# A change to a kernel

A Trainium2 kernel in Tile. Each change is traced through the code before it is run; then its result is given, and at the end why.

## The inputs

From the reference program:

~~~python
D_MODEL = 1024
BATCH = 1
SEQ = 1024
DEPTH = 1
D_MIX = D_MODEL
HG_HEADS = 4
HG_DK = 128
HG_DV = 128
HG_WIDTH = HG_HEADS * HG_DV
HG_CHUNK = 64
SG_GROUPS = 4
SG_CH = 128
SG_WIDTH = SG_GROUPS * SG_CH
SG_CHUNK = 128
IN_COLS = 3 * HG_HEADS * HG_DK + HG_WIDTH + 2 * SG_WIDTH
SPLIT_POINTS = (HG_HEADS * HG_DK, 2 * HG_HEADS * HG_DK, 2 * HG_HEADS * HG_DK + HG_WIDTH,
                2 * HG_HEADS * HG_DK + 2 * HG_WIDTH)
MOE_GROUPS = 4
MOE_EXPERTS_PER_GROUP = 8
MOE_EXPERTS = MOE_GROUPS * MOE_EXPERTS_PER_GROUP
MOE_TOP_K = 2
MOE_HIDDEN = 512
MOE_BLOCK = 128
ALPHA = (2.0 * DEPTH) ** 0.25
BETA = (8.0 * DEPTH) ** -0.25
LN_EPS = 1e-5
RMS_EPS = 1e-6
kernel_name = "hymba_hgrn2_gmlp_hiermoe_deepnorm_adaln"
_first_inputs = setup_inputs
_narrow_inputs = setup_inputs
~~~

The reference program's inputs, by name, type and shape:

~~~text
x: float32 [1, 1024, 1024]
c: float32 [1, 1024]
w_ada: float32 [1, 1024, 6144]
b_ada: float32 [1, 6144]
w_in: float32 [1, 1024, 3072]
lb_logits: float32 [2, 512]
hg_norm_w: float32 [1, 128]
sg_ln_g: float32 [1, 512]
sg_ln_b: float32 [1, 512]
sg_w: float32 [1, 4, 128, 128]
sg_b: float32 [1, 4, 128]
w_out: float32 [1, 1024, 1024]
ln1_g: float32 [1, 1024]
ln1_b: float32 [1, 1024]
router_group_w: float32 [1, 1024, 4]
router_group_b: float32 [1, 4]
router_expert_w: float32 [1, 4, 1024, 8]
router_expert_b: float32 [1, 4, 8]
w_up: float32 [1, 32, 1024, 1024]
w_down: float32 [1, 32, 512, 1024]
ln2_g: float32 [1, 1024]
ln2_b: float32 [1, 1024]
~~~

## The kernel

This version passes the check below.

~~~python
from collections import deque
from contextlib import ExitStack
import concourse.bass as bass
import concourse.tile as tile
from concourse import mybir
from concourse.bass import ds
from concourse._compat import with_exitstack
F32 = mybir.dt.float32
F32R = mybir.dt.float32r
BF16 = mybir.dt.bfloat16
I32 = mybir.dt.int32
U32 = mybir.dt.uint32
U8 = mybir.dt.uint8
AF = mybir.ActivationFunctionType
OP = mybir.AluOpType
AX = mybir.AxisListType
PSUM = bass.MemoryType.PSUM
ALPHA = 2.0 ** 0.25
LN_EPS = 1e-5
RMS_EPS = 1e-6
P = 128
T = 1024
D = 1024
NH = 4
HALF = 512
NE = 32
RING = 26
NS = 6
LEAD = 3
COLS = [slice(0, 512), slice(512, 1024)]
@with_exitstack
def tile_hybrid_moe_layer(
    ctx: ExitStack, tc: tile.TileContext,
    x: bass.AP, c: bass.AP, w_ada: bass.AP, b_ada: bass.AP, w_in: bass.AP, lb_logits: bass.AP,
    hg_norm_w: bass.AP, sg_ln_g: bass.AP, sg_ln_b: bass.AP, sg_w: bass.AP, sg_b: bass.AP,
    w_out: bass.AP, ln1_g: bass.AP, ln1_b: bass.AP, rg_w: bass.AP, rg_b: bass.AP,
    re_w: bass.AP, re_b: bass.AP, w_up: bass.AP, w_down: bass.AP, ln2_g: bass.AP, ln2_b: bass.AP,
    out: bass.AP,
):
    nc = tc.nc
    V, S, G, PE = nc.vector, nc.scalar, nc.gpsimd, nc.tensor
    dram = ctx.enter_context(tc.tile_pool(name="dram", bufs=1, space=bass.MemoryType.DRAM))
    const = ctx.enter_context(tc.tile_pool(name="const", bufs=1))
    keep = ctx.enter_context(tc.tile_pool(name="keep", bufs=1))
    y0a, y0b, y1a, uu_, vn_ = (keep.tile([P, 2048], F32, name=n) for n in ("y0a", "y0b", "y1a", "uu", "vn"))
    mixer = ExitStack()
    p1 = mixer.enter_context(tc.tile_pool(name="p1", bufs=1, reuse_waits="tile"))
    proj = ExitStack()
    p2 = proj.enter_context(tc.tile_pool(name="p2", bufs=1, reuse_waits="tile"))
    ps = proj.enter_context(tc.tile_pool(name="ps", bufs=4, space=PSUM, reuse_waits="tile"))
    ctx.enter_context(tc.manual_schedule())
    pools = [ps]
    def acc():
        return pools[0].tile([P, 512], F32, name="acc")
    def sm(shape=(P, 512)):
        return pools[0].tile(list(shape), F32, name="sm")
    def cst(shape, dt, name):
        return const.tile(shape, dt, name=name)
    def halves(t):
        return [t[:, 0:1024], t[:, 1024:2048]]
    def row_bcast(ap, n):
        return bass.AP(tensor=ap.tensor, offset=ap.offset, ap=[[0, P], [1, n]])
    def load(dst, src):
        nc.sync.dma_start(dst, src)
    QP, KS, Fg, TL, Vv_, gs_ = (p1.tile([P, 2048], F32, name=n) for n in ("QP", "KS", "Fg", "TL", "Vv", "gs"))
    vec = [p1.tile([P, 1024], F32, name=f"vec{i}") for i in range(5)]
    wct = p1.tile([P, NH, P], F32, name="wct")
    sgc = p1.tile([P, NH, P], F32, name="sgc")
    g2p = cst([P, 1024], F32, "g2p")
    xf = x[0]
    wada, win, wout = w_ada[0], w_in[0], w_out[0]
    wup, wdown = w_up[0], w_down[0]
    h2d = dram.tile([T, D], F32, name="h2d")
    xad = dram.tile([T, D], F32, name="xad")
    yd = dram.tile([2 * T, D], F32, name="yd")
    small = uu_[0:40, 1536:1664]
    load(small[0:8], c[0].rearrange("(k p) -> k p", p=P))
    load(small[8:24], b_ada[0, 0:2048].rearrange("(g p) -> g p", p=P))
    load(small[24:32], lb_logits.rearrange("r (h p) -> (r h) p", p=P))
    load(small[32:36], sg_ln_g[0].rearrange("(g p) -> g p", p=P))
    load(small[36:40], sg_ln_b[0].rearrange("(g p) -> g p", p=P))
    xstage = [vec[0:4], halves(Fg) + halves(y0b)]
    adav = wada.rearrange("(k p) n -> p k n", p=P)
    def x_tile(half, k):
        return xstage[half][k // 2].rearrange("p (j i n) -> p j i n", j=2, i=4)[:, k % 2]
    def x_load(half, k):
        load(x_tile(half, k), xf[half * HALF:(half + 1) * HALF, k * P:(k + 1) * P].rearrange("(i p) n -> p i n", p=P))
    def ada1_tile(j):
        return (TL, Vv_, gs_, KS)[j % 4].rearrange("p (k a n) -> p k a n", k=8, a=2)
    def ada1_load(j):
        for a in range(2):
            load(ada1_tile(j)[:, :, a], adav[:, :, a * 1024 + j * P:a * 1024 + (j + 1) * P])
    wraw = [p2.tile([P, 2, 512], F32, name=f"wr{k}") for k in range(3)]
    Ab = [p2.tile([P, 4, P], F32, name=f"Ab{i}") for i in range(4)]
    KT = p2.tile([P, 4, P], F32, name="KT")
    St = [p2.tile([P, 4, P], F32, name=f"St{i}") for i in range(2)]
    sq = p2.tile([P, 4, P], F32, name="sq")
    ya = p2.tile([P, 4, P], F32, name="ya")
    gnw = p2.tile([P, P], F32, name="gnw")
    whi = [p2.tile([P, 2, 512], F32R, name=f"whi{k}") for k in range(2)]
    wlo = [p2.tile([P, 2, 512], F32R, name=f"wlo{k}") for k in range(2)]
    hTh = [p2.tile([P, 512], F32R, name=f"hTh{k}") for k in range(8)]
    hTl = [p2.tile([P, 512], F32R, name=f"hTl{k}") for k in range(8)]
    units = [(half, b, kc) for half in range(2) for b in (0, 1, 2, 3, 5, 4) for kc in range(4)]
    def w_load(u):
        if u < len(units):
            half, b, kc = units[u]
            load(wraw[u % 3], win[kc * 256:(kc + 1) * 256, b * 512:(b + 1) * 512].rearrange("(j p) n -> p j n", p=P))
    def w_split(u):
        if u < len(units):
            S.activation(whi[u % 2], wraw[u % 3], AF.Copy)
            (G if u % 3 == 2 or u < 3 else V).tensor_tensor(wlo[u % 2], wraw[u % 3], whi[u % 2], op=OP.subtract)
    for j in range(4):
        ada1_load(j)
        x_load(0, j)
        if j % 2:
            w_load(j // 2)
    jp = uu_[:, 0:P].bitcast(I32)
    G.iota(jp, pattern=[[1, P]], base=0, channel_multiplier=-1)
    ident = cst([P, P], F32, "ident")
    V.tensor_scalar(ident, jp, 0.0, None, op0=OP.is_equal)
    ones = cst([P, P], F32, "ones")
    V.memset(ones, 1.0)
    ptr = sm((P, 40))
    PE.transpose(ptr, small, ident[0:40, 0:40])
    sv = cst([P, 40], F32, "sv")
    V.tensor_copy(sv, ptr)
    cact = cst([P, 8], F32, "cact")
    S.activation(cact, sv[:, 0:8], AF.Silu)
    bias1 = sv[:, 8:24].rearrange("p (a k) -> p a k", a=2)
    V.tensor_scalar(bias1[:, 1], bias1[:, 1], 1.0, None, op0=OP.add)
    lng, lnb = sv[:, 32:36], sv[:, 36:40]
    ss = cst([P, 2, 8], F32, "ss")
    sh1, sc1 = ss[:, 0], ss[:, 1]
    def ada1_sum(j):
        w = ada1_tile(j)
        ac = y1a[:, 1024 * (j % 2):1024 * (j % 2) + 512].rearrange("p (c n) -> p c n", c=2)
        for k in range(8):
            wk = w[:, k].rearrange("p a n -> p (a n)")
            if k < 2:
                V.tensor_scalar(ac[:, k], wk, cact[:, k:k + 1], None, op0=OP.mult)
            else:
                V.scalar_tensor_tensor(ac[:, k % 2], wk, cact[:, k:k + 1], ac[:, k % 2], op0=OP.mult, op1=OP.add)
        return ac
    def ada1_turn(ac):
        p = sm((P, 2))
        for a in range(2):
            for k in range(2):
                PE.matmul(p[:, a:a + 1], ac[:, k, a * P:(a + 1) * P], ones[:, 0:1], start=k == 0, stop=k == 1)
        return p
    def h_turn(half, k):
        p = sm()
        for i in range(4):
            PE.transpose(p[:, i * P:(i + 1) * P], x_tile(half, k)[:, i], ident)
        return p
    htmp = [vec[4][:, sl] for sl in COLS]
    def h_hi(k, p):
        S.activation(hTh[k], p, AF.Identity, bias=sh1[:, k:k + 1], scale=sc1[:, k:k + 1])
        S.activation(htmp[k % 2], p, AF.Identity, bias=sh1[:, k:k + 1], scale=sc1[:, k:k + 1])
    def h_lo(k):
        V.tensor_tensor(hTl[k], htmp[k % 2], hTh[k], op=OP.subtract)
    def h_split(k, p):
        h_hi(k, p)
        h_lo(k)
    Vv, gs, vn, uu = (t.rearrange("p (c n) -> p c n", c=4) for t in (Vv_, gs_, vn_, uu_))
    yA = [y0a.rearrange("p (k t) -> p k t", k=4), y1a.rearrange("p (k t) -> p k t", k=4)]
    yB = [y0b.rearrange("p (k t) -> p k t", k=4), uu]
    t128 = cst([P, 16], F32, "t128")
    rms = cst([P, 8, 4], F32, "rms")
    lb = cst([P, 4], F32, "lb")
    oml = cst([P, 4], F32, "oml")
    masks = [cst([P, 64], U8, f"mask{lv}") for lv in range(7)]
    def chd(t):
        return t.rearrange("p (c h t) -> p c h t", c=4, h=4)
    def tl(lv, pair):
        if lv == 0:
            t, o, n = Fg, 0, 2048
        elif lv < 7:
            t, o, n = TL, 2048 - (4096 >> lv), 2048 >> lv
        else:
            t, o, n = t128, 0, 16
        return t[:, o + pair * (n // 2):o + (pair + 1) * (n // 2)]
    def diag(c4):
        p = sm((P, 4, P))
        for hd in range(4):
            PE.matmul(p[:, hd], chd(KS)[:, c4, hd], chd(QP)[:, c4, hd], start=True, stop=True)
        V.tensor_tensor(Ab[c4], p, ident[:, None, :].to_broadcast([P, 4, P]), op=OP.mult)
        if c4 % 2:
            sl = slice((c4 // 2) * 1024, (c4 // 2 + 1) * 1024)
            V.tensor_tensor(QP[:, sl], QP[:, sl], Fg[:, sl], op=OP.mult)
    def level(lv, c4):
        h = 1 << lv
        nb = 64 // h
        p = sm((P, 4, nb, h))
        for hd in range(4):
            PE.matmul(p[:, hd], chd(KS)[:, c4, hd],
                      chd(QP)[:, c4, hd].rearrange("p (b two i) -> p b two i", two=2, i=h)[:, :, 1, :],
                      start=True, stop=True)
        V.copy_predicated(Ab[c4].rearrange("p d (b two i) -> p d b two i", two=2, i=h)[:, :, :, 1, :],
                          masks[lv].rearrange("p (b i) -> p b i", i=h)[:, None].to_broadcast([P, 4, nb, h]), p)
        if c4 % 2:
            pr = c4 // 2
            sl = slice(pr * 1024, (pr + 1) * 1024)
            tv = tl(lv, pr).rearrange("p (b two) -> p b two", two=2)
            n2 = 512 >> lv
            qv = QP[:, sl].rearrange("p (b two i) -> p b two i", two=2, i=h)[:, :, 1, :]
            kv = KS[:, sl].rearrange("p (b two i) -> p b two i", two=2, i=h)[:, :, 0, :]
            V.tensor_tensor(qv, qv, tv[:, :, 0:1].to_broadcast([P, n2, h]), op=OP.mult)
            V.tensor_tensor(kv, kv, tv[:, :, 1:2].to_broadcast([P, n2, h]), op=OP.mult)
            V.tensor_tensor(tl(lv + 1, pr), tv[:, :, 0], tv[:, :, 1], op=OP.mult)
    def hgrn_items():
        items = [lambda c4=c4: diag(c4) for c4 in range(4)]
        for lv in range(7):
            items += [lambda lv=lv, c4=c4: level(lv, c4) for c4 in range(4)]
        return items
    def rooted(f):
        roots.add(f)
        return f
    roots = set()
    def out_items(half):
        def turn_k(c4):
            pk = sm((P, 4, P))
            for hd in range(4):
                PE.transpose(pk[:, hd], chd(KS)[:, c4, hd], ident)
            S.activation(KT, pk, AF.Copy)
        def mix(c4):
            cg = half * 4 + c4
            p = sm((P, 4, P))
            for hd in range(4):
                PE.matmul(p[:, hd], Ab[c4][:, hd], Vv[:, c4, hd * P:(hd + 1) * P], start=True, stop=cg == 0)
                if cg > 0:
                    PE.matmul(p[:, hd], chd(QP)[:, c4, hd], St[cg % 2][:, hd], start=False, stop=True)
            r = rms[:, cg]
            S.activation(ya, p, AF.Copy)
            S.activation(sq, p, AF.Square)
            V.tensor_reduce(r, sq, axis=AX.X, op=OP.add)
            V.tensor_scalar(r, r, 1.0 / P, RMS_EPS, op0=OP.mult, op1=OP.add)
            S.activation(r, r, AF.Sqrt)
        def state(c4):
            cg = half * 4 + c4
            pn = sm((P, 4, P))
            for hd in range(4):
                PE.matmul(pn[:, hd], KT[:, hd], Vv[:, c4, hd * P:(hd + 1) * P], start=True, stop=True)
            sn = St[(cg + 1) % 2]
            if cg == 0:
                V.tensor_copy(sn, pn)
            else:
                for hd in range(4):
                    V.scalar_tensor_tensor(sn[:, hd], St[cg % 2][:, hd], t128[:, c4 * 4 + hd:c4 * 4 + hd + 1],
                                           pn[:, hd], op0=OP.mult, op1=OP.add)
        def scale(c4):
            r = rms[:, half * 4 + c4]
            V.reciprocal(r, r)
            V.tensor_tensor(ya, ya, r[:, :, None].to_broadcast([P, 4, P]), op=OP.mult)
            V.tensor_tensor(ya, ya, gs[:, c4].rearrange("p (h v) -> p h v", h=4), op=OP.mult)
        def turn_y(c4):
            pt = sm((P, 4, P))
            for hd in range(4):
                PE.transpose(pt[:, hd], ya[:, hd], ident)
            S.activation(yA[half][:, :, c4 * P:(c4 + 1) * P], pt, AF.Copy)
        last = half == 1
        items = []
        for c4 in range(5):
            if c4:
                items.append(lambda c4=c4: scale(c4 - 1))
            if c4 < 4 and not (last and c4 == 3):
                items.append(lambda c4=c4: turn_k(c4))
            else:
                items.append(lambda: None)
            if c4:
                items.append(lambda c4=c4: turn_y(c4 - 1))
            if c4 < 4:
                items.append(rooted(lambda c4=c4: mix(c4)))
                if not (last and c4 == 3):
                    items.append(lambda c4=c4: state(c4))
                else:
                    items.append(lambda: None)
        return items
    vst = cst([P, 4, 6], F32, "vst")
    vmv = cst([P, 4, 2], F32, "vmv")
    def gmlp_norms():
        def stats():
            for i in range(4):
                V.bn_aggr(vmv[:, i], vst[:, i])
            sd = vmv[:, :, 1]
            V.tensor_scalar(sd, sd, LN_EPS, None, op0=OP.add)
            S.activation(sd, sd, AF.Sqrt)
        def norm():
            sd = vmv[:, :, 1]
            V.reciprocal(sd, sd)
            for i in range(4):
                V.tensor_scalar(vn[:, i], vn[:, i], vmv[:, i, 0:1], vmv[:, i, 1:2], op0=OP.subtract, op1=OP.mult)
        return [rooted(stats), norm]
    def gmlp_mixes(half):
        def mix(c4):
            p = sm((P, 4, P))
            for g in range(4):
                PE.matmul(p[:, g], vn[:, c4, g * P:(g + 1) * P], wct[:, g], start=True, stop=True)
            t = gs[:, c4 % 2].rearrange("p (h t) -> p h t", h=4)
            for g in range(4):
                V.scalar_tensor_tensor(t[:, g], p[:, g], lng[:, g:g + 1], sgc[:, g], op0=OP.mult, op1=OP.add)
            sl = slice(c4 * P, (c4 + 1) * P)
            G.tensor_tensor(yB[half][:, :, sl], t, uu[:, :, sl], op=OP.mult)
        return [lambda c4=c4: mix(c4) for c4 in range(4)]
    def ada2_load(i):
        k, j = divmod(i, 4)
        load(halves(y1a)[i % 2], wada[k * P:(k + 1) * P, 2048 + j * 1024:3072 + j * 1024])
    def ada2_step(i):
        k, j = divmod(i, 4)
        w = halves(y1a)[i % 2]
        if i < 4:
            S.activation(vec[j], w, AF.Copy, scale=cact[:, k:k + 1])
        elif j:
            S.activation(w, w, AF.Copy, scale=cact[:, k:k + 1])
            G.tensor_tensor(vec[j], vec[j], w, op=OP.add)
        else:
            V.scalar_tensor_tensor(vec[j], w, cact[:, k:k + 1], vec[j], op0=OP.mult, op1=OP.add)
        if i + 2 < 32:
            ada2_load(i + 2)
    def ada2_row(j):
        return halves(uu_)[j % 2][0:1, :]
    def ada2_row_load(j):
        load(ada2_row(j), b_ada[0:1, 2048 + j * 1024:3072 + j * 1024])
    def ada2_row_add(j):
        G.tensor_tensor(vec[j][0:1, :], vec[j][0:1, :], ada2_row(j), op=OP.add)
    g1p, vB, vA, vab, vag = vec
    def ada2_items():
        st = {}
        def bc(j):
            r = []
            for sl in COLS:
                p = sm()
                PE.matmul(p, ones, vec[j][:, sl], start=True, stop=True)
                r.append((p, sl))
            return r
        def a():
            load(vag, row_bcast(ln1_g, 1024))
            for p, sl in bc(3):
                S.activation(g2p[:, sl], p, AF.Identity, bias=1.0)
            load(vab, row_bcast(ln1_b, 1024))
        def b():
            for p, sl in bc(0):
                S.activation(g1p[:, sl], p, AF.Identity, bias=1.0)
        def c_():
            t = halves(y1a)[0]
            for p, sl in bc(2):
                V.scalar_tensor_tensor(t[:, sl], p, 1.0, vab[:, sl], op0=OP.add, op1=OP.mult)
                V.scalar_tensor_tensor(vA[:, sl], p, 1.0, vag[:, sl], op0=OP.add, op1=OP.mult)
        def d():
            t = halves(y1a)[0]
            for p, sl in bc(1):
                V.tensor_tensor(vB[:, sl], p, t[:, sl], op=OP.add)
            S.activation(vag, vag, AF.Copy, scale=ALPHA)
            S.activation(vab, vab, AF.Copy, scale=ALPHA)
        return [a, b, lambda: None, c_, d]
    before = cst([P, P], BF16, "before")
    ones_b = cst([P, P], BF16, "ones_b")
    iota = cst([P, 256], F32, "iota")
    pv = cst([P, 1], F32, "pv")
    aid1 = cst([P, 8, 2], F32, "aid1")
    sent = cst([P, 1], F32, "sent")
    thr = cst([P, 7], F32, "thr")
    gcol = cst([P, NE], F32, "gcol")
    rw = cst([P, 8, 40], F32, "rw")
    rb = cst([1, 40], F32, "rb")
    le = cst([P, 2, 4], F32, "le")
    lm = cst([P, 4], F32, "lm")
    def const_lb():
        l0, l1 = sv[:, 24:28], sv[:, 28:32]
        V.tensor_tensor(lm, l0, l1, op=OP.max)
        V.tensor_tensor(le[:, 0], l0, lm, op=OP.subtract)
        V.tensor_tensor(le[:, 1], l1, lm, op=OP.subtract)
        S.activation(le, le, AF.Exp)
        V.tensor_tensor(lm, le[:, 0], le[:, 1], op=OP.add)
        V.reciprocal(lm, lm)
        V.tensor_tensor(lb, le[:, 0], lm, op=OP.mult)
        V.tensor_scalar(oml, lb, -1.0, 1.0, op0=OP.mult, op1=OP.add)
    def const_iotas():
        si = uu_[:, 256:320].bitcast(I32)
        G.iota(si, pattern=[[0, 64]], base=0, channel_multiplier=1)
        for lv in range(7):
            h = 1 << lv
            ti = uu_[:, 320 + 64 * lv:384 + 64 * lv].bitcast(I32)
            G.iota(ti, pattern=[[2 * h, 64 // h], [1, h]], base=h, channel_multiplier=0)
        imp = dict(allow_small_or_imprecise_dtypes=True)
        G.iota(iota, pattern=[[1, 256]], base=0, channel_multiplier=0, **imp)
        G.iota(pv, pattern=[[1, 1]], base=0, channel_multiplier=1, **imp)
        G.iota(aid1, pattern=[[256, 8], [1, 2]], base=1, channel_multiplier=2, **imp)
        G.iota(thr, pattern=[[128, 7]], base=128, channel_multiplier=0, **imp)
        G.iota(gcol, pattern=[[1, 4], [0, 8]], base=0, channel_multiplier=0, **imp)
        G.memset(ones_b, 1.0)
        G.memset(rw[:, :, 4:8], 0.0)
        G.memset(rb, -3.0e38)
    def const_masks():
        si = uu_[:, 256:320].bitcast(I32)
        for lv in range(7):
            ti = uu_[:, 320 + 64 * lv:384 + 64 * lv].bitcast(I32)
            V.tensor_tensor(ti, ti, si, op=OP.bitwise_xor)
        for lv in range(7):
            ti = uu_[:, 320 + 64 * lv:384 + 64 * lv].bitcast(I32)
            V.tensor_single_scalar(ti, ti, lv, op=OP.logical_shift_right)
        for lv in range(7):
            ti = uu_[:, 320 + 64 * lv:384 + 64 * lv].bitcast(I32)
            V.tensor_scalar(masks[lv], ti, 1.0, None, op0=OP.is_equal)
    def const_router():
        V.tensor_scalar(sent, pv, 2.0, 4096.0, op0=OP.mult, op1=OP.add)
        V.tensor_scalar(before, jp, 0.0, None, op0=OP.is_gt)
        load(rw[:, :, 0:4], rg_w[0].rearrange("(k p) g -> p k g", p=P))
        for g in range(4):
            load(rw[:, :, 8 + 8 * g:16 + 8 * g], re_w[0, g].rearrange("(k p) e -> p k e", p=P))
        load(rb[:, 0:4], rg_b)
        load(rb[:, 8:40], re_b.rearrange("o g e -> o (g e)"))
    sgraw = uu_[:, 1024:1536].rearrange("p (g s) -> p g s", g=NH)
    def const_gmlp_load():
        load(gnw, row_bcast(hg_norm_w, P))
        load(sgraw, sg_w[0].rearrange("g t s -> t g s"))
        load(sgc.rearrange("p g t -> p (g t)"), row_bcast(sg_b, 512))
    def const_gmlp():
        upto = uu_[:, 128:256]
        V.tensor_scalar(upto, jp, 0.0, None, op0=OP.is_ge)
        pw = sm((P, NH, P))
        for g in range(NH):
            PE.transpose(pw[:, g], sgraw[:, g, :], ident)
        V.tensor_tensor(wct, pw, upto[:, None, :].to_broadcast([P, NH, P]), op=OP.mult)
    def const_gmlp2():
        pr = sm((P, NH, P))
        PE.matmul(pr, ones, wct, start=True, stop=True)
        for g in range(NH):
            V.scalar_tensor_tensor(sgc[:, g], pr[:, g], lnb[:, g:g + 1], sgc[:, g], op0=OP.mult, op1=OP.add)
    wo_raw = halves(Fg) + halves(TL)
    def wo_load(k):
        load(wo_raw[k % 4], wout[k * P:(k + 1) * P, :])
    bg = deque()
    ada2 = [None]
    def run_bg():
        if bg:
            bg.popleft()()
    def unit_mm(u, a, after, part=range(4)):
        half, b, kc = units[u]
        hi, lo = whi[u % 2], wlo[u % 2]
        for i in part:
            sl = slice(i * P, (i + 1) * P)
            for j in range(2):
                k = 2 * kc + j
                st, sp = k == 0, k == 7
                if b in (0, 1, 4):
                    PE.matmul(a[i], hi[:, j, sl], hTh[k], start=st, stop=False)
                    PE.matmul(a[i], hi[:, j, sl], hTl[k], start=False, stop=False)
                    PE.matmul(a[i], lo[:, j, sl], hTh[k], start=False, stop=sp)
                else:
                    PE.matmul(a[i], hTh[k][:, sl], hi[:, j], start=st, stop=False)
                    PE.matmul(a[i], hTh[k][:, sl], lo[:, j], start=False, stop=False)
                    PE.matmul(a[i], hTl[k][:, sl], hi[:, j], start=False, stop=sp)
            after(i)
    def evac(half, b, i, p):
        pc = p.rearrange("p (c t) -> p c t", c=4)
        if b == 0:
            S.activation(chd(QP)[:, :, i], pc, AF.Silu)
        elif b == 1:
            f, k = chd(Fg)[:, :, i], chd(KS)[:, :, i]
            S.activation(f, pc, AF.Sigmoid)
            V.tensor_scalar(f, f, oml[:, i:i + 1], lb[:, i:i + 1], op0=OP.mult, op1=OP.add)
            V.tensor_scalar(k, f, -1.0, 1.0, op0=OP.mult, op1=OP.add)
        elif b == 2:
            S.activation(Vv[:, i], p, AF.Copy)
        elif b == 3:
            S.activation(gs[:, i], p, AF.Silu)
            g3 = gs[:, i].rearrange("p (h v) -> p h v", h=4)
            G.tensor_tensor(g3, g3, gnw[:, None, :].to_broadcast([P, 4, P]), op=OP.mult)
        elif b == 5:
            S.activation(vn[:, i], p, AF.Gelu)
            V.bn_stats(vst[:, i], vn[:, i])
        else:
            S.activation(uu[:, i], p, AF.Gelu)
    const_iotas()
    a = [acc() for _ in range(4)]
    ac = ada1_sum(0)
    for k in range(8):
        pm = ada1_turn(ac)
        p = h_turn(0, k)
        if k + 4 < 8:
            ada1_load(k + 4)
            x_load(0, k + 4)
            if k % 2:
                w_load(2 + k // 2)
        if k < 7:
            ac = ada1_sum(k + 1)
        V.tensor_tensor(ss[:, :, k], pm, bias1[:, :, k], op=OP.add)
        h_hi(k, p)
        if k % 2 == 0:
            w_split(k // 2)
        if k:
            h_lo(k - 1)
        if k >= 2:
            unit_mm(k // 2 - 1, a, lambda i: None, range(2) if k % 2 == 0 else range(2, 4))
    h_lo(7)
    w_load(4)
    const_gmlp_load()
    ada2_load(0)
    ada2_load(1)
    w_load(5)
    w_load(6)
    def rate(u, i):
        if u < 8:
            return 0
        if u < 19:
            return i < 3
        return 1 + (i == 1)
    for u, (half, b, kc) in enumerate(units):
        if u < 3:
            continue
        if kc == 0:
            a = [acc() for _ in range(4)] if u > 3 else a
        if u > 3:
            w_load(u + 3)
        w_split(u + 1)
        if 4 <= u < 36:
            ada2_step(u - 4)
        if u in (11, 14):
            for j in ((0, 1) if u == 11 else (2, 3)):
                ada2_row_add(j)
        if u in (9, 11):
            for j in (u - 9, u - 8):
                ada2_row_load(j)
        if u == 36:
            bg.extendleft(reversed(ada2_items()))
        if half == 0 and b == 5:
            x_load(1, 2 * kc)
            x_load(1, 2 * kc + 1)
        if u == 3:
            const_lb()
            const_masks()
        if u == 5:
            const_gmlp()
            const_router()
        if u == 6:
            const_gmlp2()
        if u == 44:
            for k in range(4):
                wo_load(k)
        turn_next = half == 0 and b == 4
        def after(i):
            if kc == 3:
                evac(half, b, i, a[i])
            for _ in range(rate(u, i)):
                if bg and not (kc == 3 and bg[0] in roots):
                    bg.popleft()()
            if turn_next and kc and i in (0, 2):
                k = 2 * (kc - 1) + i // 2
                h_split(k, h_turn(1, k))
        if u == 27:
            while bg:
                run_bg()
        unit_mm(u, a, after)
        if turn_next and kc == 3:
            for k in (6, 7):
                h_split(k, h_turn(1, k))
        if kc == 3:
            if b == 1:
                bg.extend(hgrn_items())
            elif b == 3:
                bg.extend(out_items(half))
            elif b == 5:
                bg.extend(gmlp_norms())
            elif half == 0 and b == 4:
                bg.extend(gmlp_mixes(0))
        if False and kc == 3:
            print(u, len(bg))
    while bg:
        run_bg()
    ring = [h for t in (y0a, y0b, y1a, uu_, vn_) for h in halves(t)]
    RAW = {}
    SEQ0 = [(0, k) for k in range(8)] + [(1, 0), (1, 1)]
    def e_load(i):
        e, k = SEQ0[i]
        RAW[e, k] = t = ring[(i + 8) % 10]
        load(t, wup[e, k * P:(k + 1) * P, :])
    proj.close()
    outp = ExitStack()
    p3 = outp.enter_context(tc.tile_pool(name="p3", bufs=1, reuse_waits="tile"))
    wh, wl, yhb, ylb = [], [], [], []
    for k in range(8):
        wh.append(p3.tile([P, 1024], F32R, name=f"wh{k}"))
        wl.append(p3.tile([P, 1024], F32R, name=f"wl{k}"))
        if k < 2:
            yhb.append(p3.tile([P, 8, P], F32R, name=f"yh{k}"))
            ylb.append(p3.tile([P, 8, P], F32R, name=f"yl{k}"))
    Rt = p3.tile([P, 2, P], F32R, name="Rt")
    Ct = p3.tile([P, 2, 256], F32R, name="Ct")
    ps3 = outp.enter_context(tc.tile_pool(name="ps3", bufs=1, space=PSUM, reuse_waits="tile"))
    pa = [ps3.tile([P, 512], F32, name=f"pa{n}") for n in range(2)]
    pl = ps3.tile([P, 40], F32, name="pl")
    pr = ps3.tile([P, NE], F32, name="pr")
    ptab = ps3.tile([P, 256], F32, name="tab")
    def sm(shape=(P, 512)):
        return ps3.tile(list(shape), F32, name="sm", bufs=3)
    w12 = cst([P, 8, 2], F32, "w12")
    esum = cst([P, 2, NE], BF16, "esum")
    st1 = cst([P, 2, 2, 6], F32, "st1")
    mv1 = cst([P, 2, 2], F32, "mv1")
    gl8 = cst([P, 8, 4], F32, "gl8")
    gm8 = cst([P, 8, 8], F32, "gm8")
    em8 = cst([P, 8, 8], F32, "em8")
    G.memset(esum, 0.0)
    def sct(shape, dt, name):
        return const.tile(shape, dt, name=name, bufs=2)
    def xr(tt):
        return (halves(KS) + halves(gs_)[1:])[tt % 3]
    def xr_load(tt):
        load(xr(tt), xf[tt * P:(tt + 1) * P, :])
    def y_split(tt):
        half, c4 = divmod(tt, 4)
        yh, yl = yhb[tt % 2], ylb[tt % 2]
        for i, y in enumerate((yA[half], yB[half])):
            ysl = y[:, :, c4 * P:(c4 + 1) * P]
            S.activation(yh[:, 4 * i:4 * i + 4], ysl, AF.Copy)
            V.tensor_tensor(yl[:, 4 * i:4 * i + 4], ysl, yh[:, 4 * i:4 * i + 4], op=OP.subtract)
    def rt(tt):
        return halves(Fg)[tt % 2]
    def h2t(tt):
        return halves(TL)[tt % 2]
    h2T = [QP[:, 1024 * i:1024 * (i + 1)].rearrange("p (k t) -> p k t", k=8) for i in range(2)]
    def o_mm(tt, n, ks):
        yh, yl = yhb[tt % 2], ylb[tt % 2]
        sl = COLS[n]
        for k in ks:
            PE.matmul(pa[n], yh[:, k], wh[k][:, sl], start=k == 0, stop=False)
            PE.matmul(pa[n], yh[:, k], wl[k][:, sl], start=False, stop=False)
            PE.matmul(pa[n], yl[:, k], wh[k][:, sl], start=False, stop=k == 7)
    def o_sum(tt, n):
        r, sl = rt(tt), COLS[n]
        return [lambda: V.tensor_tensor(r[:, sl], pa[n], g1p[:, sl], op=OP.mult),
                lambda: V.scalar_tensor_tensor(r[:, sl], xr(tt)[:, sl], ALPHA, r[:, sl], op0=OP.mult, op1=OP.add),
                lambda: V.bn_stats(st1[:, tt % 2, n], r[:, sl])]
    def ln_a(b):
        V.bn_aggr(mv1[:, b], st1[:, b])
        sd = mv1[:, b, 1:2]
        V.tensor_scalar(sd, sd, LN_EPS, None, op0=OP.add)
        S.activation(sd, sd, AF.Sqrt)
    def ln_b(b):
        mu, sd = mv1[:, b, 0:1], mv1[:, b, 1:2]
        V.reciprocal(sd, sd)
        V.scalar_tensor_tensor(mu, mu, -1.0, sd, op0=OP.mult, op1=OP.mult)
        return mu, sd
    def o_norm(tt):
        r = rt(tt)
        nm, rs = ln_b(tt % 2)
        for sl in COLS:
            S.activation(r[:, sl], r[:, sl], AF.Identity, bias=nm, scale=rs)
    def o_mod(tt, n):
        r, h2, sl = rt(tt), h2t(tt), COLS[n]
        V.tensor_tensor(h2[:, sl], r[:, sl], vA[:, sl], op=OP.mult)
        (V if tt == 7 else G).tensor_tensor(h2[:, sl], h2[:, sl], vB[:, sl], op=OP.add)
    def o_keep(tt):
        xa = halves(Vv_)[tt % 2]
        G.tensor_tensor(xa, rt(tt), vag, op=OP.mult)
        G.tensor_tensor(xa, xa, vab, op=OP.add)
        G.dma_start(xad[tt * P:(tt + 1) * P, :], xa)
    def o_router(tt):
        h2 = h2t(tt)
        ht = h2T[tt % 2]
        PE.matmul(pl, ones[0:1, :], rb, start=True, stop=False)
        for n in range(2):
            p = sm((P, 4, P))
            for i in range(4):
                k = 4 * n + i
                PE.transpose(p[:, i], h2[:, k * P:(k + 1) * P], ident)
            S.activation(ht[:, 4 * n:4 * n + 4], p, AF.Copy)
        nc.scalar.dma_start(h2d[tt * P:(tt + 1) * P, :], h2)
    def o_logits(tt):
        ht = h2T[tt % 2]
        for k in range(8):
            PE.matmul(pl, ht[:, k], rw[:, k], start=False, stop=k == 7)
        S.activation(gl8[:, tt], pl[:, 0:4], AF.Copy)
    def route(tt):
        gi = sct([P, 8], U32, "gi")
        gf = sct([P, 1], F32, "gf")
        es = sct([P, NE], F32, "es")
        ei = sct([P, 8], U32, "ei")
        idf = sct([P, 2], F32, "idf")
        E = sct([P, 2, NE], BF16, "E")
        rk2 = sct([P, 2, NE], F32, "rk2")
        rk = sct([P, 2], F32, "rk")
        ge = sct([P, 2, 7], F32, "ge")
        bk = sct([P, 2], F32, "bk")
        pc2 = sct([P, 2, 2], F32, "pc2")
        gm, em = gm8[:, tt], em8[:, tt]
        def ranks():
            for kk in range(2):
                PE.matmul(pr, ones_b, esum[:, kk], start=kk == 0, stop=False)
            for kk in range(2):
                PE.matmul(pr, before, E[:, kk], start=False, stop=kk == 1)
        def rows():
            V.tensor_tensor(Rt, iota[:, None, 0:P].to_broadcast([P, 2, P]),
                            pc2[:, 0, :, None].to_broadcast([P, 2, P]), op=OP.is_equal)
        def cols(kk):
            V.tensor_scalar(Ct[:, kk], iota, pc2[:, 1, kk:kk + 1], aid1[:, tt, kk:kk + 1], op0=OP.is_equal, op1=OP.mult)
        def table():
            for kk in range(2):
                PE.matmul(ptab, Rt[:, kk], Ct[:, kk], start=(tt == 0 and kk == 0), stop=(tt == 7 and kk == 1),
                          skip_group_check=True)
        first = [
            lambda: V.max(gm, pl[:, 0:8]),
            lambda: V.max_index(gi, gm, pl[:, 0:8]),
            lambda: V.tensor_copy(gf, gi[:, 0:1]),
            lambda: V.tensor_scalar(es, gcol, gf, -3.0e38, op0=OP.not_equal, op1=OP.mult),
            lambda: V.tensor_tensor(es, es, pl[:, 8:40], op=OP.add),
            lambda: V.max(em, es),
            lambda: V.max_index(ei, em, es),
            lambda: V.tensor_copy(idf, ei[:, 0:2]),
            lambda: V.tensor_tensor(E, iota[:, None, 0:NE].to_broadcast([P, 2, NE]),
                                    idf[:, :, None].to_broadcast([P, 2, NE]), op=OP.is_equal)]
        second = [
            lambda: V.tensor_tensor(rk2, E, pr[:, None, :].to_broadcast([P, 2, NE]), op=OP.mult),
            lambda: V.tensor_reduce(rk, rk2, axis=AX.X, op=OP.add),
            lambda: V.tensor_tensor(ge, rk[:, :, None].to_broadcast([P, 2, 7]),
                                    thr[:, None, :].to_broadcast([P, 2, 7]), op=OP.is_ge),
            lambda: V.tensor_reduce(bk, ge, axis=AX.X, op=OP.add),
            lambda: V.scalar_tensor_tensor(pc2[:, 1], bk, 32.0, idf, op0=OP.mult, op1=OP.add),
            lambda: V.scalar_tensor_tensor(pc2[:, 0], bk, -128.0, rk, op0=OP.mult, op1=OP.add),
            rows, lambda: cols(0), lambda: cols(1),
            lambda: V.tensor_tensor(esum, esum, E, op=OP.add)]
        return first, ranks, second, table
    def weights():
        gx = sct([P, 8, 4], F32, "gx")
        pe = sct([P, 8, 2], F32, "pe")
        den = sct([P, 2, 8], F32, "den")
        V.tensor_tensor(gx, gl8, gm8[:, :, 0:1].to_broadcast([P, 8, 4]), op=OP.subtract)
        V.tensor_tensor(pe, em8[:, :, 0:2], em8[:, :, 0:1].to_broadcast([P, 8, 2]), op=OP.subtract)
        S.activation(gx, gx, AF.Exp)
        S.activation(pe, pe, AF.Exp)
        V.tensor_reduce(den[:, 0], gx, axis=AX.X, op=OP.add)
        V.tensor_reduce(den[:, 1], pe, axis=AX.X, op=OP.add)
        V.tensor_tensor(den[:, 0], den[:, 0], den[:, 1], op=OP.mult)
        V.reciprocal(den[:, 0], den[:, 0])
        V.tensor_tensor(w12, pe, den[:, 0, :, None].to_broadcast([P, 8, 2]), op=OP.mult)
    def run(ops, m=None):
        for _ in range(len(ops) if m is None else min(m, len(ops))):
            ops.pop(0)()
    xr_load(0)
    y_split(0)
    mixes = gmlp_mixes(1)
    def wo_split(k):
        S.activation(wh[k], wo_raw[k % 4], AF.Copy)
        (G if k in (3, 6) else V).tensor_tensor(wl[k], wo_raw[k % 4], wh[k], op=OP.subtract)
        if k + 4 < 8:
            wo_load(k + 4)
    wo_split(0)
    wo_split(1)
    run(mixes, 3)
    for k in range(8):
        if k + 2 < 8:
            wo_split(k + 2)
        for n in range(2):
            o_mm(0, n, [k])
        run(mixes)
    xr_load(1)
    y_split(1)
    run(o_sum(0, 0))
    todo = None
    for tt in range(1, 10):
        late = tt >= 8
        if tt < 8:
            o_mm(tt, 0, range(8))
            if tt + 1 < 8:
                xr_load(tt + 1)
        first, ranks, second, table = todo if todo else ([], lambda: None, [], lambda: None)
        if tt <= 8:
            run(o_sum(tt - 1, 1))
            ln_a((tt - 1) % 2)
            run(first, 5)
            o_norm(tt - 1)
            run(first)
            for n in range(2):
                o_mod(tt - 1, n)
        else:
            run(first)
        ranks()
        if tt == 8:
            o_router(7)
            o_logits(7)
        run(second)
        if late:
            table()
        if tt <= 8:
            o_keep(tt - 1)
        if tt < 8:
            run(o_sum(tt, 0))
            if tt + 1 < 8:
                y_split(tt + 1)
            o_mm(tt, 1, range(6))
            o_router(tt - 1)
            o_mm(tt, 1, [6])
            o_logits(tt - 1)
            o_mm(tt, 1, [7])
            table()
        todo = route(tt - 1) if tt <= 8 else None
        if tt == 2:
            e_load(0)
            e_load(1)
        if tt == 4:
            for i in range(2, 6):
                e_load(i)
        if tt == 6:
            for i in range(6, 10):
                e_load(i)
    aid = rw.rearrange("p k n -> p (k n)")[:, 0:256].bitcast(I32)
    z = gs_[:, 1664:1920]
    V.tensor_scalar(z, ptab, 0.0, sent, op0=OP.is_equal, op1=OP.mult)
    V.scalar_tensor_tensor(aid, ptab, -1.0, z, op0=OP.add, op1=OP.add)
    pc = sm((P, NE))
    for kk in range(2):
        PE.matmul(pc, ones_b, esum[:, kk], start=kk == 0, stop=kk == 1)
    nb = cst([P, NE], I32, "nb")
    nb2 = cst([P, NE], I32, "nb2")
    nbf = cst([P, NE], F32, "nbf")
    V.tensor_scalar(nbf, pc, 127.0, None, op0=OP.add)
    V.tensor_copy(nb, nbf)
    V.tensor_single_scalar(nb2, nb, 7, op=OP.logical_shift_right)
    outp.close()
    mixer.close()
    p4 = ctx.enter_context(tc.tile_pool(name="p4", bufs=1, reuse_waits="tile"))
    ps4 = ctx.enter_context(tc.tile_pool(name="ps4", bufs=1, space=PSUM, reuse_waits="tile"))
    xg = [p4.tile([P, 1024], F32, name=f"xg{i}") for i in range(3)]
    eyo = [p4.tile([P, 1024], F32, name=f"yo{i}") for i in range(2)]
    eact = p4.tile([P, 512], F32, name="act")
    exh = [p4.tile([P, 8, P], F32R, name=f"exh{i}") for i in range(2)]
    exl = [p4.tile([P, 8, P], F32R, name=f"exl{i}") for i in range(2)]
    ehi = [p4.tile([P, 1024], F32R, name=f"ehi{i}") for i in range(NS)]
    elo = [p4.tile([P, 1024], F32R, name=f"elo{i}") for i in range(NS)]
    ehh = p4.tile([P, 4, P], F32R, name="ehh")
    ehl = p4.tile([P, 4, P], F32R, name="ehl")
    ring += [p4.tile([P, 1024], F32, name=f"ring{i}") for i in range(10, RING)]
    tok = iota.bitcast(I32)
    pup = [[ps4.tile([P, 512], F32, name=f"up{i}{n}") for n in range(2)] for i in range(2)]
    pdn = [ps4.tile([P, 512], F32, name=f"dn{n}") for n in range(2)]
    def tp():
        return ps4.tile([P, 4, P], F32, name="tp", bufs=2)
    V.tensor_single_scalar(tok, aid, 1, op=OP.logical_shift_right)
    for t in xg:
        G.memset(t, 0.0)
    SEQ = [(0, 0), (0, 1)]
    for e in range(NE):
        SEQ += [(e, k) for k in range(2, 8)]
        SEQ += [(e + 1, k) for k in range(2)] if e + 1 < NE else []
        SEQ += [(e, k) for k in range(8, 12)]
    unused = deque(ring[10:])
    def eload(i, eng=None):
        if i < len(SEQ):
            e, k = SEQ[i]
            t = RAW[e, k] = unused.popleft()
            (eng or nc.sync).dma_start(t, wup[e, k * P:(k + 1) * P, :] if k < 8 else wdown[e, (k - 8) * P:(k - 7) * P, :])
    scat = []
    def split(e, k, j, eng):
        S.activation(ehi[j], RAW[e, k], AF.Copy)
        eng.tensor_tensor(elo[j], RAW[e, k], ehi[j], op=OP.subtract)
        return ehi[j], elo[j]
    def gather(t, tcol):
        G.indirect_dma_start(out=t, out_offset=None, in_=h2d,
                             in_offset=bass.IndirectOffsetOnAxis(ap=tcol, axis=0),
                             bounds_check=T - 1, oob_is_err=False)
    def turn(b, src):
        ps = []
        for n in range(2):
            p = tp()
            for j in range(4):
                k = 4 * n + j
                PE.transpose(p[:, j], src[:, k * P:(k + 1) * P], ident)
            ps.append(p)
        for n in range(2):
            sl = slice(4 * n, 4 * n + 4)
            S.activation(exh[b][:, sl], ps[n], AF.Copy)
            V.tensor_tensor(exl[b][:, sl], ps[n], exh[b][:, sl], op=OP.subtract)
    def mm(p, xh, xl, w, n, first, last):
        hi, lo = w
        sl = COLS[n]
        PE.matmul(p[n], xh, hi[:, sl], start=first, stop=False)
        PE.matmul(p[n], xh, lo[:, sl], start=False, stop=False)
        PE.matmul(p[n], xl, hi[:, sl], start=False, stop=last)
    def up(b, k, w):
        for n in range(2):
            mm(pup[b], exh[b][:, k], exl[b][:, k], w, n, k == 0, k == 7)
    def down(k, w):
        for n in range(2):
            mm(pdn, ehh[:, k], ehl[:, k], w, n, k == 0, k == 3)
    def up_end(b, w6, w7):
        for n in range(2):
            for k, w in ((6, w6), (7, w7)):
                mm(pup[b], exh[b][:, k], exl[b][:, k], w, n, False, k == 7)
    def hidden(b, parts=1):
        S.activation(eact, pup[b][0], AF.Silu)
        m = 512 // parts
        for q in range(parts):
            sl = slice(q * m, (q + 1) * m)
            V.tensor_tensor(eact[:, sl], pup[b][1][:, sl], eact[:, sl], op=OP.mult)
    def turn_hidden(parts=1):
        m = 4 // parts
        for q in range(parts):
            p = tp()
            sl = slice(q * m, (q + 1) * m)
            for j in range(q * m, (q + 1) * m):
                PE.transpose(p[:, j], eact[:, j * P:(j + 1) * P], ident)
            S.activation(ehh[:, sl], p[:, sl], AF.Copy)
            V.tensor_tensor(ehl[:, sl], p[:, sl], ehh[:, sl], op=OP.subtract)
    def finish(b, acol):
        yo = eyo[b]
        for n in range(2):
            V.tensor_tensor(yo[:, COLS[n]], pdn[n], g2p[:, COLS[n]], op=OP.mult)
        st = G.indirect_dma_start(out=yd, out_offset=bass.IndirectOffsetOnAxis(ap=acol, axis=0),
                                  in_=yo, in_offset=None, bounds_check=2 * T - 1, oob_is_err=False)
        for s in scat:
            tc.declare_no_dep(st.ins, s.ins, reason="each assignment has a row of its own")
        scat.append(st)
    def more(e, b, slots, tcol, acol):
        w = {}
        def sp(k):
            if k < 12:
                w[k] = split(e, k, slots[k % len(slots)], V)
        ld = len(slots) - 1
        sp(0)
        turn(b, xg[2])
        for k in range(1, ld):
            sp(k)
        for k in range(8):
            sp(k + ld)
            up(b, k, w[k])
        hidden(b, 2)
        turn_hidden(2)
        for k in range(8, 12):
            sp(k + ld)
            down(k - 8, w[k])
        finish(b, acol)
    icol = [cst([P, 2], I32, f"icol{i}") for i in range(2)]
    gather(xg[0], tok[:, 0:1])
    gather(xg[1], tok[:, 1:2])
    for i in range(10, RING - 6):
        eload(i)
    W = {}
    def dg(tt, kk):
        return xg[kk][:, tt * P:(tt + 1) * P]
    def ahead(i):
        if i < len(SEQ):
            e, k = SEQ[i]
            W[i] = split(e, k, i % NS, G if k % 3 == 1 else V)
    def early(e):
        n = nc.values_load(nb2[0:1, e:e + 1], engines=[mybir.EngineType.Pool], min_val=0, max_val=8,
                           skip_runtime_bounds_check_because="1024 tokens give at most 8 blocks")
        with tc.If(n > 1):
            gather(xg[2], tok[:, NE + e:NE + e + 1])
    for i in range(LEAD):
        ahead(i)
    for i in range(RING - 6, RING):
        eload(i, nc.scalar)
    turn(0, xg[0])
    loaded = RING
    pos = 0
    for i, (e, k) in enumerate(SEQ):
        if k == 2:
            early(e)
        ahead(i + LEAD)
        if k < 6:
            up(e % 2, k, W[i])
        elif k < 8:
            if k == 7:
                up_end(e % 2, W[i - 1], W[i])
        else:
            down(k - 8, W[i])
        if k == 4 and e + 1 < NE:
            turn((e + 1) % 2, xg[(e + 1) % 2])
            if e + 2 < NE:
                gather(xg[e % 2], tok[:, e + 2:e + 3])
        if (e, k) == (1, 4):
            weights()
        if e == NE - 1 and 2 <= k < 10:
            for kk in range(2):
                V.tensor_scalar(dg(k - 2, kk), ident, w12[:, k - 2, kk:kk + 1], None, op0=OP.mult)
        if k == 7:
            hidden(e % 2)
            if e + 1 == NE:
                turn_hidden()
        if k == 0 and e:
            turn_hidden()
        if k == 11:
            b = e % 2
            finish(b, aid[:, e:e + 1])
            n = nc.values_load(nb2[0:1, e:e + 1], min_val=0, max_val=8,
                               skip_runtime_bounds_check_because="1024 tokens give at most 8 blocks")
            slots = [(i + 1 + LEAD + q) % NS for q in range(NS - LEAD)]
            with tc.If(n > 1):
                more(e, b, slots, None, aid[:, NE + e:NE + e + 1])
                with tc.If(n > 2):
                    with tc.For_i(2, n, 1) as j:
                        ic = icol[b]
                        V.tensor_copy(ic[:, 0:1], tok[:, ds(j * NE + e, 1)])
                        V.tensor_copy(ic[:, 1:2], aid[:, ds(j * NE + e, 1)])
                        gather(xg[2], ic[:, 0:1])
                        more(e, b, slots, None, ic[:, 1:2])
            unused.extend(RAW.pop((e, k)) for k in range(12))
            while unused and loaded < len(SEQ):
                eload(loaded)
                loaded += 1
            if e == NE - 2:
                l2g, l2b, *rt = [unused.popleft() for _ in range(10)]
                for tt in range(8):
                    nc.sync.dma_start(rt[tt], xad[tt * P:(tt + 1) * P, :])
                nc.sync.dma_start(l2g, row_bcast(ln2_g, 1024))
                nc.sync.dma_start(l2b, row_bcast(ln2_b, 1024))
    yv = yd.rearrange("(t k) n -> t k n", k=2)
    yt = list(unused)
    for tt in range(8):
        for kk in range(2):
            nc.sync.dma_start(yt[2 * tt + kk], yv[tt * P:(tt + 1) * P, kk])
    pt = [pup[0], pup[1], pdn]
    def t_sum(tt):
        p, r = pt[tt % 3], rt[tt]
        for n, sl in enumerate(COLS):
            for kk in range(2):
                PE.matmul(p[n], dg(tt, kk), yt[2 * tt + kk][:, sl], start=kk == 0, stop=kk == 1 and tt % 2 == 1)
            if tt % 2 == 0:
                PE.matmul(p[n], ident, r[:, sl], start=False, stop=True)
    def t_stat(tt):
        p, r = pt[tt % 3], rt[tt]
        for n, sl in enumerate(COLS):
            if tt % 2:
                V.tensor_tensor(r[:, sl], p[n], r[:, sl], op=OP.add)
                V.bn_stats(st1[:, tt % 2, n], r[:, sl])
            else:
                V.bn_stats(st1[:, tt % 2, n], p[n])
        ln_a(tt % 2)
    def t_norm(tt):
        p, r = pt[tt % 3], rt[tt]
        nm, rs = ln_b(tt % 2)
        for n, sl in enumerate(COLS):
            S.activation(r[:, sl], r[:, sl] if tt % 2 else p[n], AF.Identity, bias=nm, scale=rs)
            (V if tt == 7 else G).tensor_tensor(r[:, sl], r[:, sl], l2g[:, sl], op=OP.mult)
    def t_out(tt):
        r = rt[tt]
        for sl in COLS:
            V.tensor_tensor(r[:, sl], r[:, sl], l2b[:, sl], op=OP.add)
        nc.sync.dma_start(out[0, tt * P:(tt + 1) * P, :], r)
    for tt in range(10):
        if tt < 8:
            t_sum(tt)
        if 1 <= tt <= 8:
            t_stat(tt - 1)
            t_norm(tt - 1)
        if tt >= 2:
            t_out(tt - 2)
_INS = ['x', 'c', 'w_ada', 'b_ada', 'w_in', 'lb_logits', 'hg_norm_w', 'sg_ln_g', 'sg_ln_b', 'sg_w', 'sg_b',
        'w_out', 'ln1_g', 'ln1_b', 'router_group_w', 'router_group_b', 'router_expert_w', 'router_expert_b',
        'w_up', 'w_down', 'ln2_g', 'ln2_b']
def kernel(**inputs):
    import numpy as np
    import concourse.bacc as bacc
    from concourse.bass_utils import run_bass_kernel_spmd
    nc = bacc.Bacc("TRN2", target_bir_lowering=False, num_devices=1)
    arrays, args = {}, []
    for name in _INS:
        a = np.ascontiguousarray(inputs[name])
        arrays[f"in_{name}"] = a
        args.append(nc.dram_tensor(f"in_{name}", a.shape, mybir.dt.from_np(a.dtype), kind="ExternalInput").ap())
    o = nc.dram_tensor("out_0", (1, T, D), F32, kind="ExternalOutput").ap()
    with tile.TileContext(nc) as tc:
        tile_hybrid_moe_layer(tc, *args, o)
    r = run_bass_kernel_spmd(nc, [arrays], core_ids=[0])
    return r.results[0]["out_0"]
~~~

## The check

Each version is built for the chip and then run in the instruction-level simulator with its race detector on. The run must end, and the outputs must be finite and agree with the reference within bounds. A version can fail by a data race, a semaphore race, a deadlock, NaN or inf, wrong values, a read of memory that it has not written, or a refusal by the build. The simulator fills memory that was never written with NaN and refuses most reads of bytes that still belong to an earlier tile. Tile gives a tile its slot at its first write; tiles of one tag take their slots in the order in which the code first writes them, while other ready work may be reordered; a deadlock over slots is found when the kernel is built.

## Change 1, to the kernel above

~~~diff
--- before.py
+++ after.py
@@ -75,10 +75,10 @@
     yd = dram.tile([2 * T, D], F32, name="yd")
     small = uu_[0:40, 1536:1664]
     load(small[0:8], c[0].rearrange("(k p) -> k p", p=P))
-    load(small[8:24], b_ada[0, 0:2048].rearrange("(g p) -> g p", p=P))
-    load(small[24:32], lb_logits.rearrange("r (h p) -> (r h) p", p=P))
-    load(small[32:36], sg_ln_g[0].rearrange("(g p) -> g p", p=P))
-    load(small[36:40], sg_ln_b[0].rearrange("(g p) -> g p", p=P))
+    nc.scalar.dma_start(small[8:24], b_ada[0, 0:2048].rearrange("(g p) -> g p", p=P))
+    nc.scalar.dma_start(small[24:32], lb_logits.rearrange("r (h p) -> (r h) p", p=P))
+    nc.scalar.dma_start(small[32:36], sg_ln_g[0].rearrange("(g p) -> g p", p=P))
+    nc.scalar.dma_start(small[36:40], sg_ln_b[0].rearrange("(g p) -> g p", p=P))
     xstage = [vec[0:4], halves(Fg) + halves(y0b)]
     adav = wada.rearrange("(k p) n -> p k n", p=P)
     def x_tile(half, k):
@@ -109,7 +109,7 @@
     def w_split(u):
         if u < len(units):
             S.activation(whi[u % 2], wraw[u % 3], AF.Copy)
-            (G if u % 3 == 2 or u < 3 else V).tensor_tensor(wlo[u % 2], wraw[u % 3], whi[u % 2], op=OP.subtract)
+            (G if u % 3 == 2 or u < 4 else V).tensor_tensor(wlo[u % 2], wraw[u % 3], whi[u % 2], op=OP.subtract)
     for j in range(4):
         ada1_load(j)
         x_load(0, j)
@@ -474,24 +474,28 @@
             S.activation(uu[:, i], p, AF.Gelu)
     const_iotas()
     a = [acc() for _ in range(4)]
-    ac = ada1_sum(0)
+    def h_begin(k):
+        ac = ada1_sum(k)
+        return ada1_turn(ac), h_turn(0, k)
+    nxt = h_begin(0)
     for k in range(8):
-        pm = ada1_turn(ac)
-        p = h_turn(0, k)
+        pm, p = nxt
         if k + 4 < 8:
             ada1_load(k + 4)
             x_load(0, k + 4)
             if k % 2:
                 w_load(2 + k // 2)
-        if k < 7:
-            ac = ada1_sum(k + 1)
+        if k % 2 == 0:
+            w_split(k // 2)
         V.tensor_tensor(ss[:, :, k], pm, bias1[:, :, k], op=OP.add)
         h_hi(k, p)
-        if k % 2 == 0:
-            w_split(k // 2)
         if k:
             h_lo(k - 1)
-        if k >= 2:
+        if 2 <= k < 6:
+            unit_mm(k // 2 - 1, a, lambda i: None, range(2) if k % 2 == 0 else range(2, 4))
+        if k < 7:
+            nxt = h_begin(k + 1)
+        if k >= 6:
             unit_mm(k // 2 - 1, a, lambda i: None, range(2) if k % 2 == 0 else range(2, 4))
     h_lo(7)
     w_load(4)
~~~

### Trace

1. Hunks in order.
 - Hunk 1: four loads into `small` (rows 8:24, 24:32, 32:36, 36:40 of `uu_[0:40, 1536:1664]`) go from `nc.sync` to `nc.scalar`. Sources and destinations are unchanged.
 - Hunk 2: `w_split`'s engine test becomes `u < 4`. Only u=3 changes, from V to G. It touches `wlo[1]`, `wraw[0]` and `whi[1]`.
 - Hunk 3: `ada1_sum`, `ada1_turn` and `h_turn` are bundled in `h_begin(k)`. Iteration k uses `nxt` and issues `h_begin(k + 1)` late. `w_split` moves above the `ss` add. `unit_mm` runs before `h_begin` for 2 <= k < 6 and after it for k >= 6. Buffers: `y1a` halves, tag "sm" (4 banks), tag "acc" (4 banks), `ss`, `whi`/`wlo`, `hTh`/`hTl`, `htmp`.

2. Is the ACT-issued load legal, and is it complete before use? These are plain DRAM-to-SBUF copies without cast or transpose, and the Trainium skill says a DMA issued from ACT is HWDGE just as one from SP. The reader is `PE.transpose(ptr, small, ident[0:40, 0:40])`, which covers all 40 rows. The five writes land on disjoint partitions, so they need no order among themselves. The transpose needs all five, and completion does not follow from queue order. Tile records each write against `uu_` and gives the transpose a wait on each DMA's completion, whichever queue issued it.

3. Who else touches those bytes? `jp` is `uu_[:, 0:P]`. `const_iotas` writes columns 256:320 and 320 + 64*lv up to 768. `upto` takes 128:256 and `sgraw` takes 1024:1536. None meets 1536:1664. `ada2_row_load` at u=9 overwrites row 0 across 1024:2048 for odd j, long after the transpose in program order, and Tile sees that dependence. Can ACT stall on its own DMAs? They precede every activation and wait on nothing. The first dependent activation is `cact`, through `sv`, so all edges point backwards.

4. Hunk 2's operands: `wlo[1]` (F32R), `wraw[0]` (F32) and `whi[1]` (F32R) are all in SBUF, so the rule that GpSimd cannot touch PSUM is not engaged. The u=2 call already runs the same form on G with the same dtypes. The readers of `wlo[1]` are unit 3's matmuls at u=3 in the later loop, another engine, and they get a Tile wait. The previous contents of `wlo[1]` belong to unit 1, to be checked next.

5. Does the early `w_split` overwrite weights still in use? The splits are k=0: u=0, k=2: u=1, k=4: u=2, k=6: u=3. Units executed:
 - k=2 and 3: unit 0, with `whi[0]`.
 - k=4 and 5: unit 1, with `whi[1]`.
 - k=6 and 7: unit 2, with `whi[0]`.

 Split 2 (slot 0) at k=4 follows both halves of unit 0. Split 3 (slot 1) at k=6 follows both halves of unit 1. Unit 3 runs at u=3 in the second loop, where `w_split(4)` writes slot 0, after unit 2. The code order is right, and the WAR edges are Tile's.

6. Raw weights: `w_load(0)` and `w_load(1)` are issued in the preload loop, `w_load(2)` at k=1 and `w_load(3)` at k=3. `w_load(3)` overwrites `wraw[0]`, which split 0 read at k=0. Split 2 at k=4 reads `wraw[2]`, loaded at k=1. Split 3 at k=6 reads `wraw[0]`, loaded at k=3. After the loop, `w_load(4)` goes to slot 1 (read by split 1), `w_load(5)` to slot 2 (split 2) and `w_load(6)` to slot 0 (split 3). Each overwrite follows its reader.

7. Does `h_begin(k + 1)` read a tile whose load is not issued yet, or does a load clobber one not yet summed? `ada1_tile(j)` uses j % 4.
 - k=0: `ada1_load(4)` overwrites TL. `ada1_sum(0)` ran in `h_begin(0)` before the loop.
 - k=3: `ada1_load(7)` overwrites KS. `ada1_sum(3)` was in `h_begin(3)`, issued at k=2. `h_begin(4)` at the end of k=3 reads TL, loaded at k=0.
 - k=6: `h_begin(7)` reads KS, loaded at k=3.

 `x_tile(0, k)` has eight separate places in `vec[0:4]`. The one for k+4 is loaded at iteration k and turned at iteration k+3, so nothing is missing. Iteration 7 issues no `h_begin`, and `nxt` from k=6 is consumed there.

8. Partial sums: `ac` for j sits in `y1a` half j % 2. `h_begin(k + 1)` writes half (k+1) % 2, last read by `ada1_turn` of k-1, an earlier PE instruction. Within `ada1_sum`, k=0 and 1 assign both slices before the accumulating steps, so nothing unwritten is read. `ada2_load(0)` and `ada2_load(1)` into `y1a` still come after the loop.

9. Do the "sm" slots suffice? Writes go `ptr` slot 0, pm0 1, p0 2, pm1 3, p1 0, pm2 1, and p2, pm3 and p3 go to slots that earlier tiles have left. When `h_begin(1)` writes p1 into slot 0, `ptr` has been copied to `sv`. When `h_begin(2)` writes pm2 over pm0, the `ss` add of k=0 is already issued; p2, if it goes over p0, follows `h_hi(0, p)`, and if over pm1, the `ss` add of k=1. In general the readers of k precede `h_begin(k + 1)`, so at most two tiles are live and no slot wait points at a later instruction. The 4 "acc" plus 4 "sm" tiles fill 8 banks, as the pool sizes say.

10. Accumulation: unit groups stay open in `a[i]` while transposes and `ada1_turn` go to "sm" banks. `start` clears its own bank only, per the Trainium skill, so the open sums keep their bits. Within pm, column 0 is finished before column 1's `start`, and it is not accumulated again. For k=6 the swap of `unit_mm` and `h_begin` changes only PE order across separate banks.

11. Are `unit_mm`'s activations ready? At k=2, unit 0 needs `hTh`/`hTl` for 0 and 1. `h_lo(1)` is issued above it in the same iteration. At k=4, `h_lo(3)` comes first; at k=6, `h_lo(5)`. Unit 3 at u=3 needs 6 and 7: `h_lo(6)` at k=7, and `h_lo(7)` after the loop. `h_hi(k)` reads `ss[:, :, k]`, written on the line above. `htmp[k % 2]` is rewritten at k+2, after `h_lo(k)` at k+1.

12. Cycles: `tc.manual_schedule()` keeps program order. Sync waits for `ada1_sum(k)` before `ada1_load(k + 4)`. V's sum needs an earlier load. ACT's moved split waits for an earlier `w_load`, and PE waits on those. Every wait found points to something earlier in the text, so no ring forms. The names `nxt`, `pm` and `p` are bound before use, and no later line reads the removed outer `ac`.

13. Weighing: no fault was found. The riskiest new access is `h_begin(k + 1)` reusing "sm" banks early. It is closed by `V.tensor_tensor(ss[:, :, k], pm, ...)` and `h_hi(k, p)` standing before it. The arithmetic is the same per element, so the forecast is a pass.

Verdict before the run: it passes the check (chance of passing: 95 in 100).

### Result

The version passed the check.

## Why change 1 passed

A near version read memory that it had not written, or went out of bounds:

~~~text
RuntimeError: Attempt to read data for sbuf tensor hTl1_127 (id: 51) accessed memory that's uninitialized
~~~

From that version to this one:

~~~diff
--- before.py
+++ after.py
@@ -488,12 +488,12 @@
         if k % 2 == 0:
             w_split(k // 2)
+        V.tensor_tensor(ss[:, :, k], pm, bias1[:, :, k], op=OP.add)
+        h_hi(k, p)
+        if k:
+            h_lo(k - 1)
         if 2 <= k < 6:
             unit_mm(k // 2 - 1, a, lambda i: None, range(2) if k % 2 == 0 else range(2, 4))
         if k < 7:
             nxt = h_begin(k + 1)
-        V.tensor_tensor(ss[:, :, k], pm, bias1[:, :, k], op=OP.add)
-        h_hi(k, p)
-        if k:
-            h_lo(k - 1)
         if k >= 6:
             unit_mm(k // 2 - 1, a, lambda i: None, range(2) if k % 2 == 0 else range(2, 4))
~~~

The place where this reordering breaks most easily is the distance between `h_lo(k - 1)` and `unit_mm`. At k=2, `unit_mm(0, ...)` consumes `hTl[0]` and `hTl[1]`. `hTl[0]` is written by `h_lo(0)` at k=1, but `h_lo(1)` is issued only at k=2. In the passing version `h_lo(k - 1)` stands above the branch `if 2 <= k < 6:`, so the subtract that writes `hTl[1]` comes first in the text and the matmul depends on it. The same holds at k=4 for `hTl[3]`. At k=6 `unit_mm` sits last and `h_lo(5)` is above it.

The near version kept the early `unit_mm` but put `h_hi` and `h_lo` after `h_begin(k + 1)`. At k=2 unit 0 then read `hTl[1]` with no write of it anywhere earlier, and the run reported `hTl1_127` uninitialized. `hTh[1]` was already written by `h_hi(1, p)` at k=1, which fits the message naming `hTl1`.

The deciding rule comes from the code and the message: a dependence that Tile itself draws can only order a read after a write that the program has already issued, and the simulator refuses a matmul's read of bytes that nothing has written.

The other risk, four "sm" slots, is closed in the passing version because `pm` and `p` of step k are consumed before `h_begin(k + 1)` and at most two such tiles are live.

The trace in hindsight. The forecast was right. Step 11 decided it: "`h_lo(1)` is issued above it in the same iteration", which is exactly the order that the near version lacked, and it lacked the same order for `h_lo(3)` at k=4; at k=6 both versions issue `h_lo(5)` before `unit_mm`. Step 13, however, ranked the "sm" reuse as the riskiest access; the near run shows that the `hTl` write before `unit_mm` was the tighter place, with `h_lo(1)` and its reader in one iteration. The pass settles for the checker the ACT-issued loads of step 2, the split and raw-weight reuse of steps 5 and 6, and the slots of step 9. A run on a chip is not run.

To carry over. When a software-pipelined loop moves its consumer matmuls within an iteration, find for each operand the iteration that writes it, and check that a same-iteration write such as `h_lo(k - 1)` still stands above the first matmul that reads it.
